# A change to a kernel

A Trainium2 kernel in raw Bass. Each change is traced through the code before it is run; then its result is given, and at the end why.

## The inputs

From the reference program:

~~~python
D_MODEL = 1024
BATCH = 1
SEQ = 128
DEPTH = 2
DEC_BATCH = 1
DEC_SEQ = 512
PAST_LEN = 128
GRID_W = 64
POS_BASE = 10000.0
N_EVEN = (DEPTH + 1) // 2
N_ODD = DEPTH // 2
N_DIR = 2
A_HEADS = 12
A_HEAD_DIM = 64
D_A = A_HEADS * A_HEAD_DIM
DECAY_LORA = 64
AAA_LORA = 64
GATE_LORA = 128
B_GROUPS = 4
B_GROUP_DIM = 64
D_B = B_GROUPS * B_GROUP_DIM
D_C = 512
CONV_WIDTH = 31
D_HEADS = 4
D_HEAD_DIM = 128
D_D = D_HEADS * D_HEAD_DIM
CHUNK = 128
N_EXPERTS = 16
D_EXPERT = 1024
EC_FACTOR = 2
RMS_EPS = 1e-6
LN_EPS = 1e-5
GN_EPS = 64e-5
kernel_name = 'hybrid_rwkv7_fnet_conformer_gmlp_ec_moe_diffusion_step'
~~~

The reference program's inputs, by name, type and shape:

~~~text
x_prompt: float32 [1, 128, 1024]
x_sample: float32 [1, 512, 1024]
state_wkv: float32 [1, 1, 2, 12, 64, 64]
c: float32 [1, 1024]
c_ctx: float32 [1024]
mod_w: float32 [2, 1024, 6144]
mod_b: float32 [2, 6144]
norm_mix: float32 [2, 1024]
norm_ffn: float32 [2, 1024]
final_norm: float32 [1024]
ev_w_in: float32 [1, 1024, 2560]
ev_w_out: float32 [1, 1024, 1024]
ev_mu_rkv: float32 [1, 3, 768]
ev_mu_wag: float32 [1, 3, 1024]
ev_w0: float32 [1, 2, 768]
ev_w1: float32 [1, 2, 1024, 64]
ev_w2: float32 [1, 2, 64, 768]
ev_a0: float32 [1, 2, 768]
ev_a1: float32 [1, 2, 1024, 64]
ev_a2: float32 [1, 2, 64, 768]
ev_g1: float32 [1, 1024, 128]
ev_g2: float32 [1, 128, 768]
ev_k_k: float32 [1, 768]
ev_k_a: float32 [1, 768]
ev_r_k: float32 [1, 12, 64]
ev_gn_w: float32 [1, 768]
ev_gn_b: float32 [1, 768]
od_w_in: float32 [1, 1024, 2048]
od_w_out: float32 [1, 1024, 1024]
od_conv_w: float32 [1, 31, 512]
od_conv_b: float32 [1, 512]
od_cln_g: float32 [1, 512]
od_cln_b: float32 [1, 512]
od_vln_g: float32 [1, 512]
od_vln_b: float32 [1, 512]
od_w_s: float32 [1, 4, 128, 128]
od_b_s: float32 [1, 4, 128]
moe_router: float32 [2, 1024, 16]
moe_router_b: float32 [2, 16]
moe_w_gate: float32 [2, 16, 1024, 1024]
moe_w_up: float32 [2, 16, 1024, 1024]
moe_w_down: float32 [2, 16, 1024, 1024]
~~~

## The kernel

This version passes the check below. Parts that the changes do not touch are left out, as marked.

~~~python
from contextlib import ExitStack, contextmanager
import numpy as np
import concourse.bass as bass
from concourse import mybir
ALU = mybir.AluOpType
ACT = mybir.ActivationFunctionType
AX = mybir.AxisListType
F32 = mybir.dt.float32
F32R = mybir.dt.float32r
U8 = mybir.dt.uint8
U32 = mybir.dt.uint32
P = 128
D = 1024
KC = D // P
# ... lines 15 to 37 left out
for _name, _w in (("ident", 128), ("headones", 128), ("rsel", 16), ("dft64", 256), ("posrow", 32), ("poscol", 256), ("tri", 1024), ("eye64", 64), ("sel", 20)):
# ... lines 39 to 49 left out
def build(nc, t):
    ctx = ExitStack()
    with ctx:
# ... lines 53 to 56 left out
        def sem(name):
            if name.startswith(("slab", "act_done", "dve_done", "pool_done", "sp_done", "pe_done", "swdma")):
                if name not in lasting:
                    lasting[name] = ctx.enter_context(nc.semaphore(name))
                return lasting[name]
            if name not in passing:
                passing[name] = scope[-1].enter_context(nc.semaphore(name))
            return passing[name]
# ... lines 65 to 84 left out
        ps = ctx.enter_context(nc.psum_tensor("ps", [P, 8, 512], F32))
# ... lines 86 to 107 left out
        def turn_sums(pe, q=3):
            pe.wait_ge(sem("xsums_copied"), 1).then_inc(sem("xsums_copied"), -1)
            for tt in range(NT):
                last = pe.matmul(token_sums(q)[:, tt:tt + 1], h[:, 4, tt * P:(tt + 1) * P], C("rsel")[:, 0:1], start=True, stop=True)
            return last
        def keep_busy(pe, bank, n):
            for _ in range(n):
                pe.matmul(ps[:, bank, 0:P], ident, ident, start=True, stop=True)
# ... lines 116 to 118 left out
        def C(name):
            lo, hi = CST[name]
            return cst[:, lo:hi] if hi <= NKEEP else work["tables"][:, lo - NKEEP:hi - NKEEP]
        class Carve:
# ... lines 123 to 125 left out
            def __call__(self, *shape, parts=P):
                n = int(np.prod(shape))
                ap = self.area[0:parts, self.at:self.at + n]
# ... lines 129 to 135 left out
        ident = C("ident")
        for name in [f"slab{n}" for n in range(8)] + ["slab_free"] + ["act_done", "dve_done", "pool_done", "sp_done", "pe_done"]:
            sem(name)
        act_done, dve_done, pool_done, sp_done = (sem(e + "_done") for e in ("act", "dve", "pool", "sp"))
# ... lines 140 to 210 left out
                    if n is not None:
                        scale_x(dve, l, n)
                        dve.wait_ge(sem("h_prompt"), KC).then_inc(sem("h_prompt"), -KC)
                    else:
                        dve.wait_ge(sem("spread"), 1).then_inc(sem("spread"), -1)
                        for c in range(KC):
                            dve.scalar_tensor_tensor(h[:, c], x[:, c], V("final", c, c + 1), pair(0), ALU.mult, ALU.mult).then_inc(sem("final_ready"), 1)
                @block.sync
                def _(sp):
                    if n is None:
                        yv = t["yT"].rearrange("(c p) n -> p c n", p=P)
                        for c in range(0, KC, 2):
                            sp.wait_ge(sem("final_ready"), 2).then_inc(sem("final_ready"), -2)
                            sp.dma_start(yv[:, c:c + 2], h[:, c:c + 2]).then_inc(sem("y_out"), 16)
                        sp.wait_ge(sem("y_out"), 64).then_inc(sem("y_out"), -64)
                        return
                    if prefetch:
                        prefetch(sp)
        PAIR0 = (NT * 2 * 2 * 4 * P + NT * 2 * 2 * 2 * HD + NT * 2 * 2 * HD, NT * 2 * 2 * 4 * P + NT * 2 * 2 * 2 * HD + NT * 2 * 2 * HD + KC * 3 * P + 2 * P)
        wqkv = t["ev_w_in"][:, 0:2304].rearrange("(c p) (s q n) -> q s p c n", p=P, s=3, q=HP)
        wlow = t["lora2"].rearrange("s p (q n) -> q p s n", q=HP)
        def first_weights():
            cv = Carve(PAIR0[0])
            return cv(KC, 3, P), cv(2, P)
        def load_pair0(sp):
            win, w2 = first_weights()
# ... lines 237 to 243 stand in the diff
            return Carve(RING * 4 * 1024 + 2 * NP)(KC, 62)
        def mod_rows():
            return work["mix"][:, 0:HP].rearrange("p c n -> p (c n)")[:, 0:D]
        def load_mods(sp, n):
            sp.wait_ge(sem("slab_free"), 1).then_inc(sem("slab_free"), -1)
            l, part, k = n // 12, n // 2 % 6, n % 2
            sp.dma_start(mod_ring()[:, n % RING], t["mod_w"][l, k * 512:(k + 1) * 512, part * D:(part + 1) * D].rearrange("(c p) n -> p c n", p=P)).then_inc(sem(f"slab{n % RING}"), 16)
        def mod_slab(pe, n):
            k, i = n % 2, n // 2 - (EARLY if n >= 2 * EARLY else 0)
            first, final = n in (0, 2 * EARLY), n in (2 * EARLY - 1, 2 * PARTS - 1)
            if n == 2 * EARLY:
                pe.wait_ge(sem("mod_read"), 1).then_inc(sem("mod_read"), -1)
            pe.wait_ge(sem(f"slab{n % RING}"), 16).then_inc(sem(f"slab{n % RING}"), -16)
            for b in range(2):
                for q in range(4):
                    last = pe.matmul(ps[32 * q:32 * q + 32, 6 + b], mod_wide()[:, 4 * k + q, 30 - 2 * i:62 - 2 * i], mod_ring()[:, n % RING, q, b * 512:(b + 1) * 512],
                                    start=first, stop=final, tile_position=(0, 32 * q))
# ... lines 261 to 284 stand in the diff
                                        bcast(V(g, 8 * l, 8 * l + 8), 2, 2), ALU.add, ALU.mult).then_inc(dve_done, 1)
            dve.wait_ge(dve_done, 1).then_inc(dve_done, -1)
        def opening():
            mix, lora = work["mix"], work["lora"]
            cv = Carve()
            ring = cv(RING, 4, 1024)
            dfp = cv(2, NP)
            wide = cv(KC, 62)
            th = cv(KC, 2)
            cv = Carve(PAIR0[1])
            w1 = cv(KC, 3, P)
            wu = cv(KC, 256)
            utok = cv(NT, 2, 2, P)
            dfs = cv(4, 2, NS)
            xm = (lora, cv(3, T))
            dh = cv(2, T)
            spare = mix[:, 0:HP].rearrange("p c n -> p (c n)")
            ufeat = spare[:, D:D + 2 * T].rearrange("p (m n) -> p m n", m=2)
            m32 = spare[:, D + 2 * T:D + 2 * T + LEVELS * 4 * HD]
            dft64 = C("dft64")
            halves = ((0, NS), (NS, T))
            SUMS = 2
            with stage() as block:
                @block.sync
                def _(sp):
                    sp.sem_inc(sem("slab_free"), RING)
                    sp.dma_start(vec[:, :], t["vec"]).then_inc(sem("vec_in"), 16)
                    sp.dma_start(cst[:, :], t["cst"][:, 0:NKEEP]).then_inc(sem("const_in"), 16)
                    sp.dma_start(work["tables"][:, :], t["cst"][:, NKEEP:]).then_inc(sem("const_in"), 16)
                    sp.dma_start(x[:, :, :], t["xT"].rearrange("(c p) n -> p c n", p=P)).then_inc(sem("x_in"), 16)
                    for n in range(HERE):
                        load_mods(sp, n)
                        if n == 3:
                            sp.dma_start(wu, t["ev_w_in"][:, 3 * 768:].rearrange("(c p) n -> p c n", p=P)).then_inc(sem("wu_in"), 16)
                        if n == 5:
                            sp.dma_start(dfs, t["dft_s"].rearrange("p (c k n) -> p c k n", c=4, k=2)).then_inc(sem("dft_in"), 16)
                            sp.dma_start(dfp, t["dft_p"].rearrange("p (k n) -> p k n", k=2)).then_inc(sem("dft_in"), 16)
                        if n == 7:
                            sp.dma_start(w1, t["lora1"].rearrange("(c p) (s n) -> p c s n", p=P, s=3)).then_inc(sem("w1_in"), 16)
                        if n == 9:
                            sp.dma_start(m32, t["m8"]).then_inc(sem("m8_in"), 16)
                        if n == 11:
# ... lines 327 to 333 stand in the diff
                def _(pool):
                    pool.memset(mean1024[:, :], 1.0 / D).then_inc(pool_done, 1)
                    pool.memset(mean512[:, :], 1.0 / 512).then_inc(pool_done, 1)
                    pool.memset(ones[:, :], 1.0).then_inc(pool_done, 1)
                    for n, v in enumerate((RMS_EPS, LN_EPS, GN_EPS)):
                        pool.memset(eps[:, n:n + 1], v).then_inc(pool_done, 1)
                    pool.wait_ge(pool_done, 6).then_inc(pool_done, -6)
                    pool.wait_ge(sem("const_in"), 32).then_inc(sem("const_in"), -32)
                    pool.sem_inc(sem("ident_in"), 1)
                    pool.wait_ge(sem("x_in"), 16).then_inc(sem("x_in"), -16)
                    row = C("posrow").rearrange("p (c r) -> p c r", c=4)
                    col = C("poscol").rearrange("p (c w) -> p c w", c=4)
                    for c in range(KC):
                        g = x[:, c, 0:NS].rearrange("p (r w) -> p r w", w=64)
                        pos = bcast(row[:, c], 2, 64) if c < 4 else bcast(col[:, c - 4], 1, 8)
                        pool.tensor_tensor(g, g, pos, ALU.add).then_inc(pool_done, 1)
                        pool.wait_ge(pool_done, 1).then_inc(pool_done, -1)
                        pool.sem_inc(sem("x_ready"), 1)
                    pool.sem_inc(sem("x_final"), 1)
                    pool.wait_ge(sem("m8_in"), 16).then_inc(sem("m8_in"), -16)
                    pool.tensor_copy(work["m8"][:, :, :, :].rearrange("p l z n -> p (l z n)"), m32).then_inc(pool_done, 1)
                    pool.wait_ge(pool_done, 1).then_inc(pool_done, -1)
                @block.tensor
                def _(pe):
                    def channels(c):
                        pe.wait_ge(sem("h_sample"), 1).then_inc(sem("h_sample"), -1)
                        pe.wait_ge(sem("h_prompt"), 1).then_inc(sem("h_prompt"), -1)
# ... lines 361 to 388 left out
                    mod_slab(pe, 0)
                    mod_slab(pe, 1)
                    pe.wait_ge(sem("ident_in"), 1).then_inc(sem("ident_in"), -1)
                    sum_x(pe, 0, SUMS)
                    sum_x(pe, 1, SUMS)
                    turn_sums(pe, SUMS).then_inc(sem("ms_ready"), 1)
                    mod_slab(pe, 2)
                    mod_slab(pe, 3)
                    spread_rates(pe)
                    mod_turn(pe, EARLY)
                    pe.wait_ge(sem("wu_in"), 16).then_inc(sem("wu_in"), -16)
                    for c in range(KC):
                        channels(c)
                        if c % 2:
                            mod_slab(pe, 4 + c // 2)
                    pe.wait_ge(sem("u_sbuf"), 1).then_inc(sem("u_sbuf"), -1)
                    for tt in range(NT):
                        along_width(tt)
                    mod_slab(pe, 8)
                    pe.wait_ge(sem("utok_copied"), 2).then_inc(sem("utok_copied"), -2)
                    pe.wait_ge(sem("dft_in"), 32).then_inc(sem("dft_in"), -32)
                    along_tokens(0)
                    mod_slab(pe, 9)
                    mod_slab(pe, 10)
                    along_tokens(1)
                    mod_slab(pe, 11)
                    pe.wait_ge(sem("w1_in"), 16).then_inc(sem("w1_in"), -16)
# ... lines 416 to 421 stand in the diff
                        act.wait_ge(act_done, 1).then_inc(act_done, -1)
                        for name in names:
                            act.sem_inc(sem(name), 1)
                    act.wait_ge(sem("vec_in"), 16).then_inc(sem("vec_in"), -16)
                    act.activation(th, V("cond").rearrange("p (c r) -> p c r", r=2), ACT.Tanh, scale=0.5).then_inc(act_done, 1)
                    done("th")
                    for m in range(KC):
                        square_x(act, m)
                    copy_sums(act, SUMS)
                    act.wait_ge(sem("ms_ready"), 1).then_inc(sem("ms_ready"), -1)
                    root_rates(act, SUMS)
                    copy_rows(act)
                    for c in range(KC):
                        act.wait_ge(sem("scaled"), 1).then_inc(sem("scaled"), -1)
                        act.activation(h[:, c, 0:NS], h[:, c, 0:NS], ACT.Identity, scale=gain[:, 0, c, 0:1], bias=mod[:, 0, 0, c, 0:1]).then_inc(act_done, 1)
                        done("h_sample", "h_mixed")
                    act.wait_ge(sem("u_ready"), 1).then_inc(sem("u_ready"), -1)
                    for m in range(2):
                        act.activation(ufeat[:, m], pair(1 + m), ACT.Copy).then_inc(act_done, 1)
                    act.wait_ge(act_done, 2).then_inc(act_done, -2)
                    act.sem_inc(sem("u_sbuf"), 1)
                    for tt in range(NT):
                        act.wait_ge(sem("utok_ready"), 1).then_inc(sem("utok_ready"), -1)
                        act.activation(utok[:, tt].rearrange("p m k n -> p (m k n)"), ps[:, tt % 2], ACT.Copy).then_inc(sem("utok_copied"), 1)
                    for m in range(2):
                        act.wait_ge(sem("fourier_ready"), 1).then_inc(sem("fourier_ready"), -1)
# ... lines 448 to 453 left out
                def _(dve):
# ... lines 455 to 486 left out
                    take_mods(dve, 0, EARLY)
# ... lines 488 to 512 left out
        def even_heads():
# ... lines 514 to 549 left out
            headones = C("headones")
            eye64 = C("eye64")
            tri = C("tri").rearrange("p (z n) -> p z n", z=2)
# ... lines 553 to 558 left out
            CORNERS = ((0, 2, 0), (2, NT, 1))
            NZ = LEVELS * NT
            s0f = s0.rearrange("p z t n -> p (z t) n")
            usf = us.rearrange("p z t n -> p (z t) n")
            halves = ((0, NS), (NS, T))
            Q, K, VV = 0, 1, 2
            QUERY_ENDS = (0, 3, NT)
            def cells_of(ap, j):
                return ap[:, j:NT + ST - j:NT + ST - 1 - 2 * j]
            steps = [[(0, j), (1, ST - 1 - j)] + ([(0, ST), (1, ST)] if j == 0 else []) for j in range(ST)]
            with stage() as block:
                @block.sync
                def _(sp):
                    wv, w2v = wqkv, wlow
                    stv = t["state"].rearrange("z q p v -> q p z v")
                    outv = t["st_out"].rearrange("z q p v -> q p z v")
                    def load_vectors(i):
                        sp.dma_start(hpv, t["hpv"][bass.ds(i, 1)].rearrange("a p n -> p (a n)")).then_inc(sem("hpv_in"), 16)
                    def load_weights(i):
                        for s in (K, Q, VV):
                            sp.dma_start(win[:, :, s], wv[bass.ds(i, 1), s].rearrange("a p c n -> p (a c) n")).then_inc(sem("win_in"), 16)
                        sp.dma_start(w2, w2v[bass.ds(i, 1), :, 0:2].rearrange("a p s n -> p (a s) n")).then_inc(sem("win_in"), 16)
                    def load_gate(i):
                        sp.dma_start(wg, w2v[bass.ds(i, 1), :, 2].rearrange("a p n -> p (a n)")).then_inc(sem("wg_in"), 16)
                    def load_state(i):
                        sp.dma_start(stin, stv[bass.ds(i, 1)].rearrange("a p z v -> p (a z) v")).then_inc(sem("state_in"), 16)
# ... lines 585 to 593 stand in the diff
                        load_vectors(i + 1)
                        sp.wait_ge(sem("win_free"), 1).then_inc(sem("win_free"), -1)
                        load_weights(i + 1)
                        sp.wait_ge(sem("state_free"), 1).then_inc(sem("state_free"), -1)
                        load_state(i + 1)
                        sp.wait_ge(sem("sout_ready"), 1).then_inc(sem("sout_ready"), -1)
                        sp.dma_start(outv[bass.ds(i, 1)].rearrange("a p z v -> p (a z) v"), sout).then_inc(sem("state_out"), 16)
                        sp.wait_ge(sem("state_out"), 16).then_inc(sem("state_out"), -16)
                        sp.sem_inc(sem("sout_free"), 1)
                        sp.wait_ge(sem("wg_free"), 1).then_inc(sem("wg_free"), -1)
                        load_gate(i + 1)
                    sp.wait_ge(sem("hpv_free"), 1).then_inc(sem("hpv_free"), -1)
                    sp.wait_ge(sem("win_free"), 1).then_inc(sem("win_free"), -1)
                    load_out(sp, 0, t["ev_w_out"])
                    sp.wait_ge(sem("state_free"), 1).then_inc(sem("state_free"), -1)
                    sp.wait_ge(sem("sout_ready"), 1).then_inc(sem("sout_ready"), -1)
                    sp.dma_start(outv[HP - 1], sout).then_inc(sem("state_out"), 16)
                    sp.wait_ge(sem("mat_free"), 1).then_inc(sem("mat_free"), -1)
                    for q in range(1, 4):
                        load_out(sp, q, t["ev_w_out"])
                    sp.wait_ge(sem("wg_free"), 1).then_inc(sem("wg_free"), -1)
                    sp.wait_ge(sem("state_out"), 16).then_inc(sem("state_out"), -16)
                @block.tensor
                def _(pe):
                    HALF = ((0, HD), (HD, P))
                    def slot_read(n=1):
# ... lines 620 to 668 left out
                    def old_state(j, bank):
                        pe.wait_ge(sem("s0_ready"), 1).then_inc(sem("s0_ready"), -1)
                        for q, (z, tt) in enumerate(steps[j]):
                            pe.matmul(ps[:, bank, q * P:(q + 1) * P], ar[:, z, tt, 0], s0[:, z, tt], start=True, stop=False)
                            for hh in range(2):
                                lo, hi = hh * HD, hh * HD + HD
                                last = pe.matmul(ps[:, bank, q * P + lo:q * P + hi], mat[:, tt, z, hh, 2], vtok[:, tt, lo:hi], start=False, stop=hh == 1)
                        last.then_inc(sem("r_ready"), 1)
                    def heads(following):
                        n = 0
                        for tt in range(NT):
                            if tt in QUERY_ENDS[:-1]:
                                pe.wait_ge(sem("feat_ready"), 1).then_inc(sem("feat_ready"), -1)
                            for z in range(2):
                                if n == 2:
                                    pe.wait_ge(sem("ymean_read"), 1).then_inc(sem("ymean_read"), -1)
# ... lines 685 to 759 left out
                        def corner(g):
                            upto("yw_copied", NZ - NT + g + 1)
                            first, end, bank = CORNERS[g >= CORNERS[1][0]]
                            for hh in range(2):
                                for z, (lo, hi) in enumerate(HALF):
                                    at = (g - first) * P + hh * HD
                                    last = pe.matmul(ps[lo:hi, bank, at:at + HD], yw[lo:hi, g, 0, hh], invT(g, z, hh, lo, hi), start=True, stop=True)
                            if g == end - 1:
                                last.then_inc(sem("corner_ready"), 1)
                        for q in range(NZ + 2):
# ... lines 770 to 775 left out
                            if q == NZ:
                                if following:
# ... lines 778 to 784 left out
                            if following and q == 2:
                                take_weights()
                            if following and q % 3 == 2 and q < 3 * KC:
# ... lines 788 to 791 left out
                        if following:
# ... lines 793 to 797 left out
                        for j, cells in enumerate(steps):
                            if j:
                                old_state(j, 6)
                                if following:
# ... lines 802 to 808 left out
                            if following:
                                ahead(3 * j + 1)
                            if not following:
# ... lines 812 to 821 left out
                            if not following:
                                keep_busy(pe, 5, 5)
                            if following:
                                ahead(3 * j + 2)
                        for tt in range(NT):
                            for z in range(2):
                                last = pe.matmul(pair(3)[:, tt * P:(tt + 1) * P], s0[:, z, tt], ar[:, z, tt, 1], start=z == 0, stop=False)
                            if following and tt + 1 in QUERY_ENDS[1:]:
# ... lines 830 to 833 left out
                                    pe.matmul(pair(3)[lo:hi, tt * P:(tt + 1) * P], us[:, z, tt, lo:hi], mat[:, tt, z, hh, 1], start=False, stop=False)
                                for hh in range(2):
                                    lo, hi = hh * HD, hh * HD + HD
                                    last = pe.matmul(pair(3)[lo:hi, tt * P:(tt + 1) * P], vtok[:, tt, lo:hi], mat[:, tt, z, hh, 3], start=False, stop=z == 1)
                        last.then_inc(sem("y_ready"), 1)
                        if following:
                            slot_read()
                        pe.wait_ge(sem("wg_in"), 16).then_inc(sem("wg_in"), -16)
                        for a, b in halves:
                            last = pe.matmul(pair(0)[:, a:b], wg, lora[:, 2, a:b], start=True, stop=True)
                        last.then_inc(sem("gate_ready"), 1)
                        pe.wait_ge(sem("y_sbuf"), 1).then_inc(sem("y_sbuf"), -1)
                        for a, b in halves:
                            last = pe.matmul(pair(2)[:, a:b], headones, ysb[:, a:b], start=True, stop=True)
                        last.then_inc(sem("ymean_ready"), 1)
                        if not following:
                            y_variance()
                            pe.wait_ge(sem("slab0"), 16).then_inc(sem("slab0"), -16)
                            for c in EARLY_OUT:
                                out_chunk(pe, 0, c, c == 0, False)
                            pe.wait_ge(sem("ymean_read"), 1).then_inc(sem("ymean_read"), -1)
                            for c in EARLY_OUT:
                                out_chunk(pe, 1, c, c == 0, False)
                    def slabs(a, b):
                        for n in range(a, b):
                            mod_slab(pe, n)
# ... lines 860 to 886 stand in the diff
                    heads(False)
                @block.scalar
                def _(act):
                    def done(*names):
                        act.wait_ge(act_done, 1).then_inc(act_done, -1)
                        for name in names:
                            act.sem_inc(sem(name), 1)
                    def copy_raw(s, q, *names):
                        act.wait_ge(sem("e_ready"), 1).then_inc(sem("e_ready"), -1)
                        if s == VV:
                            act.wait_ge(sem("r_shifted"), 1).then_inc(sem("r_shifted"), -1)
                        act.activation(raw[:, place[s]], pair(q), ACT.Copy).then_inc(act_done, 1)
                        done("raw_ready", "e_read", *names)
                    def decay_tanh(z, lw=lw, q=None):
                        if z == 0:
                            act.wait_ge(sem("hv_act"), 1).then_inc(sem("hv_act"), -1)
                        act.wait_ge(sem("e_ready"), 1).then_inc(sem("e_ready"), -1)
                        act.activation(lw[z], pair(1 - z if q is None else q), ACT.Tanh, scale=0.5, bias=hv[:, 12 + z:13 + z]).then_inc(act_done, 1)
                        done("e_read", "lw_ready")
                    def icl_tanh(z, q, *names):
                        act.wait_ge(sem("e_ready"), 1).then_inc(sem("e_ready"), -1)
                        if z == 0:
                            act.wait_ge(sem("k_shifted"), 1).then_inc(sem("k_shifted"), -1)
                        act.activation(icl[z], pair(q), ACT.Tanh, scale=0.5, bias=hv[:, 14 + z:15 + z]).then_inc(act_done, 1)
                        done("e_read", "icl_ready", *names)
                    def rel_done():
# ... lines 913 to 926 left out
                    def copy_r(j, bank):
                        act.wait_ge(sem("r_ready"), 1).then_inc(sem("r_ready"), -1)
                        n = len(steps[j])
                        act.activation(rs[:, 0:n], ps[:, bank, 0:n * P].rearrange("p (u n) -> p u n", u=n), ACT.Copy).then_inc(act_done, 1)
# ... lines 931 to 943 left out
                    def heads(following):
# ... lines 945 to 955 left out
                        for u in range(NZ):
# ... lines 957 to 959 left out
                            if u == 3 * KC:
                                act.wait_ge(sem("tail_done"), 1).then_inc(sem("tail_done"), -1)
                                if following:
                                    copy_raw(K, 0)
                        for first, end, bank in CORNERS:
                            n = end - first
                            act.wait_ge(sem("corner_ready"), 1).then_inc(sem("corner_ready"), -1)
                            act.activation(mat[0:HD, first:end, 0, :, 0, HD:P], ps[0:HD, bank, 0:n * P].rearrange("p (t h n) -> p t h n", t=n, h=2), ACT.Copy).then_inc(act_done, 1)
                            act.activation(mat[HD:P, first:end, 1, :, 0, 0:HD], ps[HD:P, bank, 0:n * P].rearrange("p (t h n) -> p t h n", t=n, h=2), ACT.Copy).then_inc(act_done, 1)
                            act.wait_ge(act_done, 1).then_inc(act_done, -1)
                            done("corner_copied")
                        if following:
                            decay_tanh(0, q=2)
                        for j, cells in enumerate(steps):
                            if j:
                                copy_r(j, 6)
                            if following and j == 1:
# ... lines 977 to 986 left out
                            if following:
# ... lines 988 to 997 left out
                        if following:
# ... lines 999 to 1001 left out
                        done("y_sbuf", *(() if following else ("mat_free",)))
                        if following:
# ... lines 1004 to 1010 left out
                        if not following:
# ... lines 1012 to 1021 left out
                    copy_raw(Q, 1)
                    icl_tanh(0, 1)
                    copy_raw(VV, 0)
                    icl_tanh(1, 1, "win_free")
                    copy_rows(act)
                    act.wait_ge(sem("ahead_done"), 1).then_inc(sem("ahead_done"), -1)
                    act.sem_inc(sem("gate_read"), 1)
                    act.sem_inc(sem("gate_copied"), 1)
                    copy_bonus()
                    act.activation(ysq, rkv[:, VV], ACT.Square).then_inc(act_done, 1)
                    done("ysq_ready")
                    for i in range(HP - 1):
                        heads(True)
                    heads(False)
                @block.gpsimd
                def _(pool):
                    pool.memset(s0, 0.0).then_inc(pool_done, 1)
                    pool.memset(gnv, 0.0).then_inc(pool_done, 1)
                    pool.wait_ge(pool_done, 2).then_inc(pool_done, -2)
                    pool.sem_inc(sem("s0_zero"), 1)
                    with pool.Fori(0, HP) as i:
                        for s in (K, Q, VV):
                            src, out = raw[:, place[s]], shf[:, place[s]]
                            pool.wait_ge(sem("raw_ready"), 1).then_inc(sem("raw_ready"), -1)
                            pool.tensor_tensor(out[:, 1:T - 1], src[:, 0:T - 2], src[:, 2:T], ALU.add).then_inc(pool_done, 1)
                            pool.wait_ge(pool_done, 1).then_inc(pool_done, -1)
                            pool.tensor_copy(out[:, 0:NS + 1:NS], src[:, 1:NS + 2:NS]).then_inc(pool_done, 1)
# ... lines 1049 to 1055 stand in the diff
                @block.vector
                def _(dve):
                    def done(n=1):
                        dve.wait_ge(dve_done, n).then_inc(dve_done, -n)
                    def col(name, k=0):
                        n = HPV[name] + k
                        return hv[:, n:n + 1]
                    def vectors():
                        dve.wait_ge(sem("hpv_in"), 16).then_inc(sem("hpv_in"), -16)
                        dve.tensor_copy(hv[:, 0:NHPV], hpv).then_inc(dve_done, 1)
                        dve.tensor_scalar(hv[:, 12:16], hpv[:, 3:7], 0.5, None, ALU.mult).then_inc(dve_done, 1)
                        dve.tensor_scalar(hv[:, 16:17], hpv[:, 8:9], -1.0, 1.0, ALU.mult, ALU.add).then_inc(dve_done, 1)
                        done(3)
                        dve.sem_inc(sem("hv_act"), 1)
                        dve.sem_inc(sem("hpv_free"), 1)
                    def decay(z, lw=lw):
                        dve.wait_ge(sem("lw_ready"), 1).then_inc(sem("lw_ready"), -1)
                        dve.tensor_scalar(lw[z], lw[z], -EXPH / 2, -EXPH / 2, ALU.mult, ALU.add).then_inc(dve_done, 1)
                        done()
                        for tt in range(NT):
                            dve.tensor_tensor_scan(rel[:, z, tt, 1:P + 1], ones[:, :], lw[z][:, tt * P:(tt + 1) * P], 0.0, ALU.mult, ALU.add).then_inc(dve_done, 1)
                        done(NT)
                        dve.tensor_scalar(ctr, rel[:, z, :, P], 0.5, None, ALU.mult).then_inc(dve_done, 1)
                        done()
                        dve.tensor_tensor(rel[:, z, :, 1:P + 1], rel[:, z, :, 1:P + 1], bcast(ctr, 2, P), ALU.subtract).then_inc(dve_done, 1)
                        dve.tensor_scalar(rel[:, z, :, 0], ctr, -1.0, None, ALU.mult).then_inc(dve_done, 1)
                        done(2)
# ... lines 1083 to 1116 left out
                        dve.tensor_tensor(kn, kn, rkv[:, K], ALU.mult).then_inc(dve_done, 1)
                        done()
                        dve.wait_ge(sem("exp_ready"), 1).then_inc(sem("exp_ready"), -1)
                        dve.tensor_tensor(kp[:, z], tiles(kn), fb[z], ALU.mult).then_inc(dve_done, 1)
                        dve.tensor_copy(ec[:, z], eN[:, z, :, 0]).then_inc(dve_done, 1)
                        done(2)
                    def norm_features(z):
                        b = icl[z]
                        dve.scalar_tensor_tensor(b, b, -1.0, kk, ALU.mult, ALU.mult).then_inc(dve_done, 1)
                        done()
                        dve.tensor_tensor(nb[:, z], tiles(b), fb[z], ALU.mult).then_inc(dve_done, 1)
                        done()
                    def features(z):
                        key_features(z)
                        norm_features(z)
                    def bonus_input():
                        dve.scalar_tensor_tensor(shf[:, 0], rkv[:, Q], col("r_k"), rkv[:, K], ALU.mult, ALU.mult).then_inc(dve_done, 1)
                        done()
                        dve.sem_inc(sem("bonus_in"), 1)
                        dve.sem_inc(sem("ahead_done"), 1)
                    def queries(following):
                        for a, b in zip(QUERY_ENDS, QUERY_ENDS[1:]):
                            if following:
                                dve.wait_ge(sem("ar_read"), 1).then_inc(sem("ar_read"), -1)
                            for z in range(2):
                                dve.tensor_tensor(ar[:, z, a:b, 0], tiles(kk)[:, a:b], fa[z][:, a:b], ALU.mult).then_inc(dve_done, 1)
# ... lines 1143 to 1149 stand in the diff
                        done()
                        dve.sem_inc(sem("yc_ready"), 1)
                    def y_rate(k):
                        if k == 0:
                            dve.wait_ge(sem("yroot_ready"), 1).then_inc(sem("yroot_ready"), -1)
                        dve.reciprocal(root[:, k * 160:(k + 1) * 160], root[:, k * 160:(k + 1) * 160]).then_inc(dve_done, 1)
                        done()
                    def y_scaled():
                        dve.tensor_tensor(yc, yc, root, ALU.mult).then_inc(dve_done, 1)
                        done()
                    def y_shifted():
                        dve.tensor_scalar(yc, yc, gnv[:, 0:1], gnv[:, 1:2], ALU.mult, ALU.add).then_inc(dve_done, 1)
                        done()
                        dve.tensor_tensor(yc, yc, bon, ALU.add).then_inc(dve_done, 1)
                        done()
                    def y_gated(slot):
                        dve.wait_ge(sem("gate_copied"), 1).then_inc(sem("gate_copied"), -1)
                        dve.tensor_tensor(mix[:, slot].rearrange("p a n -> p (a n)"), yc, gate, ALU.mult).then_inc(dve_done, 1)
                        done()
                    def bonus():
                        dve.wait_ge(sem("bonus_copied"), 1).then_inc(sem("bonus_copied"), -1)
                        dve.tensor_tensor(bon, shf[:, 0], rkv[:, VV], ALU.mult).then_inc(dve_done, 1)
                        dve.tensor_copy(gnv, hv[:, HPV["gn_w"]:HPV["gn_w"] + 2]).then_inc(dve_done, 1)
                        done(2)
                    def tail(n, i):
                        if n < 4:
# ... lines 1176 to 1196 left out
                    def heads(i, following):
# ... lines 1198 to 1240 left out
                        if following:
# ... lines 1242 to 1245 left out
                        if following:
# ... lines 1247 to 1249 left out
                        if following:
                            key_features(1)
                            normed_k()
                            shift(Q)
                        advance(2)
                        if following:
                            norm_features(0)
                            norm_features(1)
                            shift(VV)
                            bonus_input()
                            queries(True)
                        y_centred()
                        dve.sem_inc(sem("ymean_read"), 1)
                        if not following:
                            for k in range(4):
                                y_rate(k)
                            y_scaled()
                            y_shifted()
                            y_gated(slice(0, 1))
                    dve.wait_ge(sem("s0_zero"), 1).then_inc(sem("s0_zero"), -1)
                    vectors()
                    shift(K)
                    decay(0)
                    decay(1, (lw0, bon))
                    normed_k()
                    shift(Q)
                    features(0)
# ... lines 1277 to 1287 stand in the diff
        def out_proj(l):
            with stage() as block:
                @block.sync
                def _(sp):
                    sp.dma_start(x[:, :, :], t["xsave"].rearrange("(c p) n -> p c n", p=P)).then_inc(sem("x_back"), 16)
                @block.tensor
                def _(pe):
                    for m in range(KC):
                        if m < 2:
                            last = out_chunk(pe, m, HP - 1, False, True)
                        else:
                            if m % 2 == 0:
                                pe.wait_ge(sem(f"slab{m // 2}"), 16).then_inc(sem(f"slab{m // 2}"), -16)
                            if m >= 4:
                                pe.wait_ge(sem("out_read"), 2 if m == 4 else 1).then_inc(sem("out_read"), -2 if m == 4 else -1)
                            for c in range(KC):
                                last = out_chunk(pe, m, c, c == 0, c == KC - 1)
                        last.then_inc(sem("out_ready"), 1)
                        if m == KC - 2:
                            sum_x(pe, 0)
                    pe.wait_ge(sem("out_read"), 3).then_inc(sem("out_read"), -3)
                    keep_busy(pe, 0, 6)
                    sum_x(pe, 1)
                    turn_sums(pe)
                @block.scalar
                def _(act):
# ... lines 1314 to 1326 left out
        def norm_route(l, prefetch):
# ... lines 1328 to 1334 left out
            left = cv(NS, parts=48)
            vi = cv(2, CAPS, parts=48)
# ... lines 1337 to 1339 left out
            with stage() as block:
# ... lines 1341 to 1363 left out
                def _(pe):
# ... lines 1365 to 1378 left out
                    for tt in range(NT):
                        last = pe.matmul(ps[:, 4, tt * E:(tt + 1) * E], part[:, tt * P:(tt + 1) * P], C("rsel"), start=True, stop=True)
# ... lines 1381 to 1702 left out
        def odd_mixer():
# ... lines 1704 to 1718 left out
            bs = cv(4, P, parts=1)
# ... lines 1720 to 2061 left out
def _constants():
# ... lines 2063 to 2085 left out
    put("sel", np.tile(np.eye(32)[:, 0:20], (4, 1)))
# ... lines 2087 to 2142 left out
~~~

## The check

Each version is built for the chip and then run in the instruction-level simulator with its race detector on. The run must end, and the outputs must be finite and agree with the reference within bounds. A version can fail by a data race, a semaphore race, a deadlock, NaN or inf, wrong values, a read of memory that it has not written, or a refusal by the build. The simulator fills memory that was never written with NaN and refuses most reads of bytes that still belong to an earlier tile.

## Change 1, to the kernel above

~~~diff
--- before.py
+++ after.py
@@ -237,7 +237,7 @@
             for s in range(3):
                 sp.dma_start(win[:, :, s], wqkv[0, s]).then_inc(sem("slab4"), 16)
             sp.dma_start(w2, wlow[0, :, 0:2]).then_inc(sem("slab4"), 16)
-        RING, PARTS, EARLY, HERE = 3, 12, 2, 12
+        RING, PARTS, EARLY, HERE, BESIDE = 3, 12, 2, 12, 6
         def mod_ring():
             return Carve()(RING, 4, 1024)
         def mod_wide():
@@ -261,24 +261,25 @@
             last.then_inc(sem("slab_free"), 1)
             if final:
                 pe.drain().then_inc(sem("rows_ready"), 1)
-        def mod_turn(pe, parts):
+        def mod_turn(pe, parts, bank=6):
             w = 2 * parts
             pe.wait_ge(sem("rows_copied"), 1).then_inc(sem("rows_copied"), -1)
             for j in range(KC):
-                last = pe.matmul(ps[:, 6, w * j:w * j + w], mod_rows()[:, j * P:(j + 1) * P], C("sel")[:, 0:w], start=True, stop=True)
+                last = pe.matmul(ps[:, bank, w * j:w * j + w], mod_rows()[:, j * P:(j + 1) * P], C("sel")[:, 0:w], start=True, stop=True)
             last.then_inc(sem("mod_done"), 1)
         def copy_rows(act):
             act.wait_ge(sem("rows_ready"), 1).then_inc(sem("rows_ready"), -1)
             act.activation(mod_rows(), psf[:, 6 * 512:8 * 512], ACT.Copy).then_inc(sem("rows_copied"), 1)
-        def take_mods(dve, a, b):
+        def take_mods(dve, a, b, bank=6):
             dve.wait_ge(sem("mod_done"), 1).then_inc(sem("mod_done"), -1)
             out = mod[:, :, :, :, :].rearrange("p l s j r -> p (l s) j r")[:, a:b]
             bias = V("mod_b").rearrange("p (s j) -> p s j", j=KC)[:, a:b]
-            got = ps[:, 6, 0:2 * KC * (b - a)].rearrange("p (j s r) -> p s j r", j=KC, r=2)
+            got = ps[:, bank, 0:2 * KC * (b - a)].rearrange("p (j s r) -> p s j r", j=KC, r=2)
             for i in range(b - a):
                 dve.tensor_tensor(out[:, i], got[:, i], bcast(bias[:, i], 2, 2), ALU.add).then_inc(dve_done, 1)
             dve.wait_ge(dve_done, b - a).then_inc(dve_done, a - b)
-            dve.sem_inc(sem("mod_read"), 1)
+            if b < PARTS:
+                dve.sem_inc(sem("mod_read"), 1)
         def take_gain(dve, l, n):
             part, g = ((1, "norm_mix"), (4, "norm_ffn"))[n]
             dve.scalar_tensor_tensor(gain[:, 2 * l + n], mod[:, l, part], 1.0,
@@ -327,7 +328,7 @@
                             sp.wait_ge(sem("x_final"), 1).then_inc(sem("x_final"), -1)
                             sp.dma_start(t["xsave"].rearrange("(c p) n -> p c n", p=P), x[:, :, :]).then_inc(sem("x_saved"), 16)
                     load_pair0(sp)
-                    for n in range(HERE, HERE + RING):
+                    for n in range(HERE, HERE + BESIDE + RING):
                         load_mods(sp, n)
                     sp.wait_ge(sem("x_saved"), 16).then_inc(sem("x_saved"), -16)
                 @block.gpsimd
@@ -416,6 +417,8 @@
                     pe.wait_ge(sem("fourier_read"), 2).then_inc(sem("fourier_read"), -2)
                     for c in range(KC):
                         low_rank(c)
+                        if c >= KC - BESIDE:
+                            mod_slab(pe, HERE + c - (KC - BESIDE))
                 @block.scalar
                 def _(act):
                     def done(*names):
@@ -585,9 +588,10 @@
                     load_vectors(0)
                     load_state(0)
                     load_gate(0)
-                    for n in range(HERE + RING, 2 * PARTS):
+                    for n in range(HERE + BESIDE + RING, 2 * PARTS):
                         load_mods(sp, n)
                     sp.wait_ge(sem("slab_free"), RING).then_inc(sem("slab_free"), -RING)
+                    sp.sem_inc(sem("invT_free"), 1)
                     sp.sem_inc(sem("sout_free"), 1)
                     with sp.Fori(0, HP - 1) as i:
                         sp.wait_ge(sem("hpv_free"), 1).then_inc(sem("hpv_free"), -1)
@@ -860,27 +864,26 @@
                     pe.wait_ge(sem("slab4"), 64).then_inc(sem("slab4"), -64)
                     project(K, 0, range(KC))
                     low_rank(0, 0, 1)
-                    slabs(12, 13)
+                    slabs(18, 19)
                     slot_read()
                     low_rank(0, 1, 0)
                     slot_read()
                     project(Q, 1, (0, 1))
-                    slabs(13, 14)
+                    slabs(19, 20)
                     slot_read()
                     knorm(0)
                     project(Q, 1, range(2, KC))
-                    slabs(14, 16)
+                    slabs(20, 21)
                     slot_read()
                     project(VV, 0, (0, 1))
                     slot_read()
                     low_rank(1, 0, 1)
-                    slabs(16, 17)
+                    slabs(21, 22)
                     project(VV, 0, range(2, KC))
                     slot_read()
                     low_rank(1, 1, 1)
-                    slabs(17, 2 * PARTS)
-                    mod_turn(pe, PARTS - EARLY)
-                    pe.wait_ge(sem("mod_read"), 1).then_inc(sem("mod_read"), -1)
+                    slabs(22, 2 * PARTS)
+                    mod_turn(pe, PARTS - EARLY, 5)
                     slot_read(2)
                     for i in range(HP - 1):
                         heads(True)
@@ -1049,7 +1052,7 @@
                             pool.tensor_copy(out[:, NS - 1:T:NP], src[:, NS - 2:T - 1:NP]).then_inc(pool_done, 1)
                             pool.wait_ge(pool_done, 2).then_inc(pool_done, -2)
                             pool.sem_inc(sem("shf_ready"), 1)
-                        pool.wait_ge(sem("invT_free"), 1).then_inc(sem("invT_free"), -1)
+                        pool.wait_ge(sem("invT_free"), 2).then_inc(sem("invT_free"), -2)
                         pool.tensor_copy(xx.rearrange("p g z k h n -> p (g z k h) n"), bcast(eye64, 1, NT * 8)).then_inc(pool_done, 1)
                         pool.wait_ge(pool_done, 1).then_inc(pool_done, -1)
                         pool.sem_inc(sem("invT_reset"), 1)
@@ -1143,7 +1146,7 @@
                                 dve.tensor_tensor(ar[:, z, a:b, 1], tiles(rkv[:, Q])[:, a:b], fr[z][:, a:b], ALU.mult).then_inc(dve_done, 1)
                             done(4)
                             dve.sem_inc(sem("feat_ready"), 1)
-                        dve.sem_inc(sem("invT_free"), 1)
+                        dve.sem_inc(sem("invT_free"), 2 if following else 1)
                     def y_centred():
                         dve.wait_ge(sem("ymean_ready"), 1).then_inc(sem("ymean_ready"), -1)
                         dve.scalar_tensor_tensor(yc, pair(2), -1.0 / HD, ysb, ALU.mult, ALU.add).then_inc(dve_done, 1)
@@ -1277,11 +1280,11 @@
                     shift(VV)
                     features(1)
                     bonus_input()
-                    take_mods(dve, EARLY, PARTS)
+                    queries(False)
+                    take_mods(dve, EARLY, PARTS, 5)
+                    dve.sem_inc(sem("ymean_read"), 1)
                     for l, n in ((0, 1), (1, 0), (1, 1)):
                         take_gain(dve, l, n)
-                    queries(False)
-                    dve.sem_inc(sem("ymean_read"), 1)
                     for i in range(HP - 1):
                         heads(i, True)
                     heads(HP - 1, False)
~~~

### Trace

**Step 1. Hunks in order.**
- Constants: BESIDE=6 is added beside RING=3, PARTS=12, EARLY=2, HERE=12.
- `mod_turn`, `take_mods`: the PSUM bank becomes an argument, default 6. `mod_read` is raised only if `b < PARTS`.
- Opening, sync: loads 12..20 instead of 12..14 (slab0..2, `slab_free`, ring).
- Opening, tensor: `mod_slab` 12..17 between the `low_rank` chunks (banks 6, 7).
- Heads, sync: loads 21..23; a new `invT_free` +1 after the `slab_free` wait.
- Heads, tensor: slabs 18..23; `mod_turn` into bank 5; the `mod_read` wait is removed.
- Pool: `invT_free` wait goes from 1 to 2.
- `queries`: raises `invT_free` by 2 or 1.
- Heads, vector: `queries(False)` moves ahead of `take_mods`, now on bank 5; `ymean_read` is raised after `take_mods`.

**Step 2. Are all 24 slabs loaded and consumed once?** Loads are 0..11, 12..20 and 21..23. In the opening, PE consumes 0..11, then for c=2 slab 12+2-2=12, for c=5 slab 15, for c=7 slab 17. The heads consume 18, 19, 20, 21, then `slabs(22, 2 * PARTS)` gives 22 and 23. Each index occurs once, in order.

**Step 3. `slab_free` and the ring slots.** The start value is 3. Load 12 needs the release by slab 9, load 18 the release by slab 15, load 20 that of slab 17, load 23 that of slab 20. Load 18 goes into slot 0, which slab 15 has just read, and the release is attached to slab 15's last matmul. The Trainium skill's page on TensorE says that matmuls complete in program order, so that release covers all eight matmuls of the slab. After 24 loads the final wait for 3 needs all 27 increments, hence slab 23 finished. The count balances.

**Step 4. Can the opening now deadlock?** SP reaches loads 12..20 after `x_final`, which Pool raises after adding the positions, with no wait on PE between. PE's `mod_slab` 12 needs load 12, which needs slab 9, earlier on PE. Loads 18..20 need slabs 15..17, all in the opening. No cycle appears. `x_saved` is waited for after that, as before.

**Step 5. Do slabs 12..17 disturb `low_rank`, or the reverse?** The body of `low_rank` is left out. Banks 6 and 7 carry one accumulation from slab 4 (`first`) to slab 23 (`final`), live already across this `low_rank` loop before the change. Anything of `low_rank` in those banks would have broken the passing sums. The inserted matmuls touch only 6 and 7, with `start=False`, so they clear no bits of other banks.

**Step 6. Are the slab operands intact there?** The opening's first carve ends at 12288+256+496+16=13056. With NT=5, `PAIR0[0]` is 10240+2560+1280=14080, so `load_pair0` writes above `wide`. The second carve begins at 14080+3072+256=17408. `wide` and ring are not overlaid in the opening. The column window for n=23 has i=9, so 12..44, inside 62.

**Step 7. `mod_read`.** The opening raises it once (b=2) and slab 4 takes it. In the heads b=12, no raise, and the matching wait is gone. Zero remains.

**Step 8. What did the removed wait protect?** It kept bank 6 from being rewritten before DVE read the turned rows. Those rows are now in bank 5. Banks 6 and 7 are read last by ACT's `copy_rows`, and `mod_turn` waits for `rows_copied` before any later PE work. So reuse of 6 and 7 is ordered.

**Step 9. Who rewrites bank 5 before DVE reads it?** T is 640, so a `pair` spans two banks, and `pair(2)` is taken as banks 4 and 5 (its definition is left out). `ymean` goes to `pair(2)`; PE's `if n == 2: pe.wait_ge(sem("ymean_read"), 1)` guards its reuse in `heads`. That guard has to cover bank 5 in the steady state, where DVE's `y_centred` reads `pair(2)`. For the first head, DVE raises `ymean_read` only after `take_mods` has waited on its `dve_done`. The same guard therefore covers the 160 columns. Before that, the prelude's `project`, `low_rank` and `knorm` calls name slots 0 and 1; the arguments' meaning is in unprinted lines, but ACT's reads there are `pair(0)` and `pair(1)`.

**Step 10. `queries(False)` early: does it overwrite the ring?** It writes `ar`, formerly after `mod_done`. The first 14080 elements are sized NT·2·2·4·P, which fits `mat`; NT·2·2·2·HD, which fits `xx` (NT·8 blocks of 64); and NT·2·2·HD, which fits `yw`. `ar` is also 2560 elements, so size alone does not separate it from `xx`. The factors z, k, h and n match `xx`, and the printed new `invT_free` guard is on the `xx` write. The carve itself is left out, so this place stays a small doubt.

**Step 11. Is `xx` itself guarded?** At 10240..12800 it overlaps ring and `wide`. Pool now needs 2: one from `queries(False)`, one from SP after `sp.wait_ge(sem("slab_free"), RING)`. By step 3 that means slab 23 is finished. `mat` and `yw` hold copies of PE results that come after slab 23 on PE's queue.

**Step 12. Can two DVE increments meet Pool's wait without SP's?** DVE's next raise is +2 in `heads(0, True)`, behind `ar_read`. That lies after the corner products and the state steps, which need the inverses built from `xx`, hence Pool's first reset. The exact `invT_reset` wait is unprinted. Totals: 1+1+5·2=12 against HP=6 waits of 2.

**Step 13. Does moving `queries` cause a cycle?** `queries(False)` skips `ar_read` and waits for no PE. `take_mods` then waits `mod_done`, which needs ACT's `copy_rows`, whose predecessors are the prelude copies. ACT's `ahead_done` was raised earlier by `bonus_input`. PE reaches `mod_turn` without `feat_ready`. It ends.

**Step 14. Legality.** Bank 5 is written by PE and read by DVE with one PSUM input; 20·8=160 columns fit in 512. Values are unchanged, since order and windows of accumulation are the same.

**Step 15. Weighing.** No fault follows from the printed lines. The riskiest new access is `mod_turn` into bank 5, closed by the `ymean_read` raise behind `take_mods` and PE's wait at n == 2; second is the early `ar` write, whose place is unprinted. A pass is forecast, a data race being the likeliest alternative.

Verdict before the run: it passes the check (chance of passing: 82 in 100).

### Result

The version passed the check. It also gave the right result on a Trainium2 chip.

## Why change 1 passed

A near version failed with a data race:

~~~text
RaceCondition: Single-core race (core 0)
WRITE(wk_0) without proper synchronization with prior op READ(wk_0) which is PE instruction #389, but this WRITE is only synchronized with PE instructions through #378.
Prior Instruction I-991 :  PE Matmult out=[dt.float32@ps_set+265216:[[4096, 32], [1, 512]]] in=[dt.float32@wk_0_set+10240:[[32416, 128], [1, 512]], dt.float32@wk_0_set+12928:[[32416, 128], [1, 32]]] start_tensor_calc=False stop_tensor_calc=True tile_size=(128, 32) tile_position=(0, 64) 
Current Instruction I-8501 :  PL TensorCopy out=[dt.float32@wk_0_set+10240:[[32416, 128], [1, 2560]]] in=[dt.float32@tables_0_set+1568:[[1652, 128], [0, 40], [1, 64]]]  update:S[pool_done]++1
~~~

From that version to this one:

~~~diff
--- before.py
+++ after.py
@@ -592,4 +592,5 @@
                         load_mods(sp, n)
                     sp.wait_ge(sem("slab_free"), RING).then_inc(sem("slab_free"), -RING)
+                    sp.sem_inc(sem("invT_free"), 1)
                     sp.sem_inc(sem("sout_free"), 1)
                     with sp.Fori(0, HP - 1) as i:
@@ -1052,5 +1053,5 @@
                             pool.wait_ge(pool_done, 2).then_inc(pool_done, -2)
                             pool.sem_inc(sem("shf_ready"), 1)
-                        pool.wait_ge(sem("invT_free"), 1).then_inc(sem("invT_free"), -1)
+                        pool.wait_ge(sem("invT_free"), 2).then_inc(sem("invT_free"), -2)
                         pool.tensor_copy(xx.rearrange("p g z k h n -> p (g z k h) n"), bcast(eye64, 1, NT * 8)).then_inc(pool_done, 1)
                         pool.wait_ge(pool_done, 1).then_inc(pool_done, -1)
@@ -1146,5 +1147,5 @@
                             done(4)
                             dve.sem_inc(sem("feat_ready"), 1)
-                        dve.sem_inc(sem("invT_free"), 1)
+                        dve.sem_inc(sem("invT_free"), 2 if following else 1)
                     def y_centred():
                         dve.wait_ge(sem("ymean_ready"), 1).then_inc(sem("ymean_ready"), -1)
~~~

The weakest place is `xx`, which Pool resets with `pool.tensor_copy(xx...)`. It shares work memory with `mod_ring()` slot 2 and `mod_wide()`. Before the change, `queries(False)` ran after `take_mods`, hence after `mod_done`, so its `invT_free` increment implied that every slab had been read. Change 1 moves `queries(False)` ahead, so that increment no longer implies that the last slabs have been read.

The near version shows the result. Pool writes 2560 elements from 10240. The Matmult reads the ring at 10240 and the wide table at 12928. With `wide` at 12288+256=12544, the offset 384 is 62·6+12: k=1, q=2, i=9, which is slab 23, the last one. Pool was ordered only through PE #378, and the read is #389.

The rule is the checker's, stated in the message: a write must be synchronized with a prior read. Here SP adds `sp.sem_inc(sem("invT_free"), 1)` after `sp.wait_ge(sem("slab_free"), RING)`, which needs all 27 increments, and Pool waits for 2. The first reset therefore needs both DVE and SP. Later heads get 2 from `2 if following else 1`, so 1+1+5·2=12 meets six waits of 2. The version also gave the right result on the chip.

The trace in hindsight. The forecast was right. Step 11, with step 3's 27 increments and step 12's total of 12, decided it: the second `invT_free` token comes only after slab 23. Step 15 ranked bank 5 and the early `ar` write as the riskiest accesses, while the near run shows the `xx` reset to be the place that breaks.

Step 5 rested on the left-out `low_rank`, step 9 on the left-out `pair` and cell banks, steps 10 and 11 on the left-out carve, and step 12 on the unprinted `invT_reset` wait. The message confirms `xx` at 10240 with 2560 elements. The pass settles the `ar` doubt and the bank 5 doubt for the checker; it does not print where `ar` lies.

To carry over. When a producer is moved ahead of a wait, list the buffers whose reuse its semaphore released through that wait, and check that another increment, given after the last read, now holds back each overlaying write.
